# A change to a kernel

A Trainium2 kernel in raw Bass. Each change is traced through the code before it is run; then its result is given, and at the end why.

## The inputs

From the reference program:

~~~python
D_MODEL = 1024
BATCH = 1
SEQ = 128
DEPTH = 2
DEC_BATCH = 1
DEC_SEQ = 256
PAST_LEN = 128
GRID_W = 64
CHUNK = 128
Q_BLOCK = 128
SGU_GROUPS = 4
SGU_WIDTH = 256
MLA_HEADS = 4
MLA_Q_LORA = 256
MLA_KV_LORA = 128
MLA_NOPE = 64
MLA_ROPE = 32
MLA_V = 64
NA_HEADS = 4
NA_HEAD_DIM = 64
NA_WIN_ROWS = 8
NA_WIN_COLS = 16
DIFF_HEADS = 4
DIFF_QK_DIM = 64
DIFF_V_DIM = 2 * DIFF_QK_DIM
N_BRANCHES = 4
PEER_HEADS = 8
PEER_N_KEYS = 128
PEER_N_EXPERTS = PEER_N_KEYS * PEER_N_KEYS
PEER_KEY_DIM = 256
PEER_TOPK = 16
PEER_TOKEN_BLOCK = 128
ROPE_THETA = 10000.0
LN_EPS = 1e-6
NEG_BIG = -1e30
DEEPNORM_ALPHA = (2 * DEPTH) ** 0.25
DEEPNORM_BETA = (8 * DEPTH) ** -0.25
SPLITS = (SGU_WIDTH, SGU_WIDTH,
          MLA_Q_LORA, MLA_KV_LORA, MLA_ROPE,
          NA_HEADS * NA_HEAD_DIM, NA_HEADS * NA_HEAD_DIM, NA_HEADS * NA_HEAD_DIM,
          DIFF_HEADS * 2 * DIFF_QK_DIM, DIFF_HEADS * 2 * DIFF_QK_DIM, DIFF_HEADS * DIFF_V_DIM)
IN_WIDTH = sum(SPLITS)
~~~

The reference program's inputs, by name, type and shape:

~~~text
x_prompt: float32 [1, 128, 1024]
x_sample: float32 [1, 256, 1024]
cache_mla_ckv: float32 [1, 2, 128, 128]
cache_mla_krope: float32 [1, 2, 128, 32]
cache_na_k: float32 [1, 2, 128, 4, 64]
cache_na_v: float32 [1, 2, 128, 4, 64]
cache_diff_k: float32 [1, 2, 128, 4, 128]
cache_diff_v: float32 [1, 2, 128, 4, 128]
c: float32 [1, 1024]
c_ctx: float32 [1024]
w_mod: float32 [2, 1024, 6144]
b_mod: float32 [2, 6144]
w_in: float32 [2, 1024, 3232]
sgu_norm_g: float32 [2, 256]
sgu_w: float32 [2, 4, 128, 128]
sgu_b: float32 [2, 4, 128]
mla_q_norm_g: float32 [2, 256]
mla_w_uq: float32 [2, 256, 384]
mla_kv_norm_g: float32 [2, 128]
mla_w_ukv: float32 [2, 128, 512]
na_rpb: float32 [2, 4, 15, 31]
diff_lambda_q1: float32 [2, 64]
diff_lambda_k1: float32 [2, 64]
diff_lambda_q2: float32 [2, 64]
diff_lambda_k2: float32 [2, 64]
diff_norm_g: float32 [2, 128]
w_branch_a: float32 [2, 256, 1024]
w_branch_b: float32 [2, 256, 1024]
w_branch_c: float32 [2, 256, 1024]
w_branch_d: float32 [2, 512, 1024]
w_gate: float32 [2, 1024, 4096]
b_gate: float32 [2, 4096]
w_out: float32 [2, 1024, 1024]
ln1_g: float32 [2, 1024]
ln1_b: float32 [2, 1024]
peer_w_q: float32 [2, 1024, 2048]
peer_subkeys: float32 [2, 8, 2, 128, 128]
peer_u: float32 [2, 16384, 1024]
peer_v: float32 [2, 16384, 1024]
ln2_g: float32 [2, 1024]
ln2_b: float32 [2, 1024]
~~~

## The kernel

This version passes the check below. Parts that the changes do not touch are left out, as marked.

~~~python
from contextlib import ExitStack
import math
import numpy as np
import concourse.bass as bass
from concourse import mybir
F32 = mybir.dt.float32
I32 = mybir.dt.int32
U32 = mybir.dt.uint32
ALU = mybir.AluOpType
ACT = mybir.ActivationFunctionType
AX = mybir.AxisListType
P = 128
D = 1024
KD = D // P
DEPTH = 2
NT = 3
GRID_W = 64
EPS = 1e-6
ALPHA = (2 * DEPTH) ** 0.25
HEADS = 4
NOPE, ROPE, MV = 64, 32, 64
MQK = NOPE + ROPE
NA_D = 64
DQK, DV = 64, 128
PH, TOPK, NKEYS = 8, 16, 128
NEXP = NKEYS * NKEYS
KSEL = PH * TOPK
# ... lines 28 to 30 left out
AU, AV, CQ, CKV, KR, NQ, NK, NV, DQ, DK, DVO = 0, 256, 512, 768, 896, 928, 1184, 1440, 1696, 2208, 2720
C_CKV, C_KR, C_NK, C_NV, C_DK, C_DV, C_W = 0, 128, 160, 416, 672, 1184, 1696
OUT_A, OUT_B, OUT_C, OUT_D = 0, 256, 512, 768
R_SG, R_KVG, R_DG, R_LAM, R_L1G, R_W = 0, 256, 384, 512, 768, 2816
C_BM, C_BG, C_SB, C_QG, C_LI, C_LO, C_L2, COLS = 0, 48, 80, 84, 86, 88, 89, 105
# ... lines 36 to 39 left out
B_NQ, B_NK, B_DQ, B_DK, TT_BLOCKS = 3, 5, 7, 11, 15
TT_SRC = [[CQ, CQ + 128, CKV], [NQ, NQ + 128, NK, NK + 128],
          [DQ + 128 * i for i in range(4)], [DK + 128 * i for i in range(4)]]
# ... lines 43 to 48 stand in the diff
STAGES = [(0, (0,)), (0, (1, 2)), (1, (0,)), (1, (1, 2))]
LATENT, CONTEXT = (1, 3), (0, 2)
# ... lines 51 to 117 stand in the diff
    shape[axis] = n
    return ap.broadcast_to(shape)
def heads_of(m):
    return [(i, kind, h) for kind in "BCD" for i in range(len(STAGES[m][1])) for h in range(HEADS)]
def head_step(m, w):
    heads = heads_of(m)
    scores = [("s", m, w, n) for n in range(2 if heads[w][1] == "D" else 1)] if w < len(heads) else []
    pt = [("pt", m, w - HEAD_LAG)] if 0 <= w - HEAD_LAG < len(heads) else []
    o = [("o", m, w - HEAD_LAG - 1)] if w > HEAD_LAG else []
    return scores, pt + o
def branch_items(m, b):
    ot = [("ot", m, b, k) for k in range(BRANCH_K[b])]
    out = []
    for half in range(2):
        gates = [("gate", m, b, 4 * half + n) for n in range(4)]
# ... lines 133 to 144 left out
    per = len(heads) // 3
# ... lines 146 to 148 left out
        scores, rest = head_step(m, w)
# ... lines 150 to 173 left out
def stage_items(m):
    l, tiles = STAGES[m]
    T = len(tiles)
# ... lines 177 to 198 left out
    out += [("h2", m, i, q) for i in range(T) for q in range(2)]
    for c in range(16):
        out.append(("pq", m, c))
# ... lines 202 to 209 stand in the diff
    def proj(j):
        return [("proj", 1, j, i) for i in range(len(latent))]
    begin = [("begin", 1)] + [("hT", 1, i, q) for i in range(len(latent)) for q in range(2)]
# ... lines 213 to 215 left out
    first = stages[0].index(("topk", 0, 0, 1, 0))
# ... lines 217 to 219 left out
    rest = proj(5) + proj(6) + mod_items(0, [10]) + mod_items(0, [11]) + gates_first(1)
    step = -(-len(late) // len(rest))
# ... lines 222 to 226 left out
WORK = work()
PLACE = {x: n for n, x in enumerate(WORK)}
def cost(x):
    T = len(STAGES[x[1]][1])
    return {"mod": 7, "modt": 1, "macc": 6, "hT": 1, "proj": 7, "norms": 12 * T, "gate": 1.8 * T, "sgu": 1, "tt": 1,
            "mq": 2, "kv": 1, "mqt": 1, "mkt": 1, "s": 1.5, "pt": 1, "o": 1, "ot": 1, "br": 0.6 * T, "outs": 8, "gb": 1.5,
            "mix": 7, "ln1": 9, "h2T": 2, "h2": 1, "pq": 1.8 * T, "ps": 1, "topk": 12 / HEAD_GROUPS}.get(x[0], 0)
def deal(first, last, steps):
    total = sum(cost(x) for x in WORK[first:last])
    out, done, n = [], 0.0, first
    for i in range(len(steps)):
        while n < last and done < total * (i + 1) / len(steps):
            done += cost(WORK[n])
# ... lines 240 to 299 stand in the diff
        for _i in range(len(STAGES[_x[1]][1])):
            _made += 1
            XN_NO["hT", _x[1], _i] = _made
# ... lines 303 to 311 stand in the diff
        return "av"[x[3] % 2]
    if kind == "pq":
        return "av"[x[2] % 2]
    if kind in ("mod", "modt"):
        return "a" if x[3] or x[2] >= 10 else "v"
    if kind == "tt":
        return "v" if x[3] == 0 else "a"
    if kind == "s":
# ... lines 320 to 326 stand in the diff
EVAC_COUNT = []
_seen = {"v": 0, "a": 0, "p": 0}
# ... lines 329 to 335 left out
C_HEADS = [x for x in ROWS if heads_of(x[0])[x[1]][1] == "C" and x[0] in LATENT]
SLOTS = []
for _x in WORK:
# ... lines 339 to 374 left out
    m, T = s[1], len(STAGES[s[1]][1])
# ... lines 376 to 384 left out
        of = BRANCH_K[s[2]] // 2
# ... lines 386 to 402 left out
class Views:
    def __init__(self, work, words, T, base):
# ... lines 405 to 407 left out
        at = [base]
# ... lines 409 to 414 left out
        self.T, self.N, self.blocks = T, N, blocks
        self.hT = region(take(KD * N), KD * N).rearrange("p (k n) -> p k n", k=KD)
        po = take(T * IN_W)
        self.proj = region(po, T * IN_W).rearrange("p (t n) -> p t n", t=T)
        to = take(TT_BLOCKS * keys)
# ... lines 420 to 434 left out
        if latent:
# ... lines 436 to 439 left out
            extra = take(2 * 384)
            self.PB = [self.proj[:, r // 2, DQ + 384 * (r % 2):DQ + 384 * (r % 2) + 384] for r in range(4)]
# ... lines 442 to 448 stand in the diff
            self.modacc = region(take(1024), 1024).rearrange("p (c n) -> p c n", c=2)
            o = take(10 * P)
# ... lines 451 to 458 left out
        self.ln1 = region(po + D, 2 * D)
        self.qT = region(po, 16 * N).rearrange("p (c n) -> p c n", c=16)
        end = po + 16 * N
# ... lines 462 to 464 left out
        self.S = [region(scores + 2048 * i, 2048).rearrange("p (c n) -> p c n", c=16) for i in range(T)]
# ... lines 466 to 469 left out
        self.sel = region(small + 640, 256).rearrange("p (r n) -> p r n", r=2)
        self.end = at[0]
        assert latent or base or self.end <= MORE_AT
M_WORDS = 25952
HEAD_BASE = 10560
def build(nc, a, outs):
    with ExitStack() as ctx:
        def sb(name, words, dt=F32):
            return ctx.enter_context(nc.sbuf_tensor(name, [P, words], dt))
        def sem(name):
            return ctx.enter_context(nc.semaphore(name))
        x = sb("x", NT * D)[:, :].rearrange("p (t d) -> p t d", t=NT)
        rows = sb("rows", R_L1G)
        cols = sb("cols", DEPTH * COLS)[:, :].rearrange("p (l n) -> p l n", l=DEPTH)
# ... lines 484 to 489 left out
        work = sb("work", M_WORDS)
        i16 = sb("i16", 256, U32)[:, :].rearrange("p (c k) -> p c k", c=16)
        bi = sb("bi", 256, U32)[:, :].rearrange("p (r n) -> p r n", r=2)
# ... lines 493 to 517 stand in the diff
                return wring[:, p * W_SLOT:p * W_SLOT + width]
            return ring[:, (p - W_RING) * W_SLOT:(p - W_RING) * W_SLOT + width]
        def h2_of(t):
            return h2a[:, :] if t == 0 else VIEW[LATENT[0]].h2[:, t - 1, :]
        setup_loaded, silu_done = sem("setup_loaded"), sem("silu_done")
        psum_full, dve_evac, act_evac, probs_ready = sem("psum_full"), sem("dve_evac"), sem("act_evac"), sem("probs_ready")
        w_ready = [sem(f"w_ready{i}") for i in range(HEAD_SLOTS)]
        part_used = sem("part_used")
        rows_in, cache_in, bias_in, ln1_in = (sem(n) for n in ("rows_in", "cache_in", "bias_in", "ln1_in"))
        stored, y_stored = sem("stored"), sem("y_stored")
        dve_step = sem("dve_step")
        macc_ready, xn_ready, norms_ready, new_ready, kb_ready = (
            sem(n) for n in ("macc_ready", "xn_ready", "norms_ready", "new_ready", "kb_ready"))
        cols_ready = sem("cols_ready")
        lam_in, lam_out, sq_in, sq_out, psq_in, psq_out = (sem(n) for n in ("lam_in", "lam_out", "sq_in", "sq_out", "psq_in", "psq_out"))
# ... lines 533 to 542 stand in the diff
            eng.wait_ge(psum_full, INDEX[name] + 1)
        def evacuated(eng, name):
            n = INDEX[name]
            eng.wait_ge({"v": dve_evac, "a": act_evac, "p": probs_ready}[EVAC_BY[n]], probs_count(name) if EVAC_BY[n] == "p" else EVAC_COUNT[n])
# ... lines 547 to 555 left out
        with nc.Block() as block:
            @block.sync
            def _(sp):
                for t in range(NT):
                    src = a["x_prompt"][0] if t == 0 else a["x_sample"][0, (t - 1) * P:t * P, :]
                    sp.dma_start(x[:, t, :], src).then_inc(setup_loaded, 16)
# ... lines 562 to 565 left out
                for n, s in enumerate(SLOTS):
                    if W_BEFORE[n] is not None:
# ... lines 568 to 570 left out
                        elif before[0] == "mod" and mod_by_vector(before[2], before[3]):
                            sp.wait_ge(macc_ready, before[3] - 3)
# ... lines 573 to 575 left out
                    l, key = (s[2], (s[0],) + s[3:]) if s[0] == "mod" else (STAGES[s[1]][0], (s[0],) + s[2:])
                    sp.dma_start(weights(n, width), a["wpack"][l, PACK_OF[key], :, 0:width]).then_inc(w_ready[W_PLACE[n]], 16)
                for n, (l, t) in enumerate(EXPERT_TILES):
                    if l == DEPTH - 1:
                        sp.wait_ge(x_ready, n + 1)
                        sp.dma_start(outs[0][0] if t == 0 else outs[1][0, (t - 1) * P:t * P, :], x[:, t, :]).then_inc(y_stored, 16)
                sp.wait_ge(y_stored, 16 * NT)
                sp.wait_ge(stored, 16 * 6 * DEPTH)
            @block.tensor
            def _(pe):
                pe.wait_ge(setup_loaded, 16 * 7)
                pe.wait_ge(silu_done, 1)
                def slot(s, k):
                    n = SLOT_OF[s]
                    pe.wait_ge(w_ready[W_PLACE[n]], 16 * W_USE[n])
                    return weights(n, slot_width(s)).rearrange("p (k n) -> p k n", k=k)
                def room(name):
# ... lines 593 to 617 stand in the diff
                        out = room(it)
                        if kind == "fg":
# ... lines 620 to 624 left out
                        last.then_inc(psum_full, 1)
                for it in PROGRAM:
# ... lines 627 to 631 left out
                    l, tiles = STAGES[m]
                    T, N = v.T, v.N
# ... lines 634 to 815 left out
                            last = nc.tensor.matmul(out[:, 0:P if what == "D" else 64], v.PT[w % 2][:, b, :], val,
                                                    start=(b == 0), stop=(b == v.blocks - 1))
# ... lines 818 to 836 left out
                    elif kind == "h2":
# ... lines 838 to 842 left out
                        last.then_inc(psum_full, 1)
                    elif kind == "pq":
# ... lines 845 to 849 left out
                        last.then_inc(psum_full, 1)
                    elif kind == "ps":
# ... lines 852 to 854 left out
                        if (i, q) == (0, 0):
                            all_evacuated(pe, [("pq", m, c) for c in range(16)])
                        for n in range(4):
# ... lines 858 to 863 stand in the diff
                nc.scalar.activation(silu, silu, ACT.Silu).then_inc(silu_done, 1)
                def taken(ins):
                    return ins.then_inc(act_evac, 1)
                sq, psq = [0], [0]
                def square_roots(width, scale):
                    sq[0] += 1
# ... lines 870 to 911 stand in the diff
                        nc.scalar.activation(pstat[:, 1:2], pstat[:, 0:1], ACT.Sqrt, bias=consts[:, K_EPS:K_EPS + 1]).then_inc(psq_out, 1)
                def shift_scale(it, sh, sc):
                    kind, m, i, q = it
                    l, tiles = STAGES[m]
# ... lines 916 to 923 left out
                for it in PROGRAM:
# ... lines 925 to 930 left out
                    T, N = v.T, v.N
# ... lines 932 to 940 left out
                    elif kind == "mod" and EVAC_BY[INDEX[it]] == "a":
# ... lines 942 to 944 left out
                        else:
                            act.wait_ge(experts_ready, HEAD_GROUPS * TILE_NO[(l, 0)])
                            act.wait_ge(cols_ready, DEPTH)
                        taken(nc.scalar.copy(v.modacc[0:2, it[2] % 2, :], bank(it)[0:2, :]))
                    elif kind == "modt" and EVAC_BY[INDEX[it]] == "a":
                        full(act, it)
                        j = it[2]
                        l_ = it[3]
# ... lines 953 to 956 left out
                    elif kind == "proj":
                        j, i = it[2:]
                        width = min(512, IN_W - 512 * j)
                        full(act, it)
                        taken(nc.scalar.activation(v.proj[:, i, 512 * j:512 * j + width], bank(it)[:, 0:width], ACT.Gelu if j == 0 else ACT.Copy))
                    elif kind == "norms":
                        if m in LATENT:
                            act.wait_ge(experts_ready, HEAD_GROUPS * (TILE_NO[(l, 0)] + 1))
                            if l:
                                act.wait_ge(x_ready, 3)
                            act.dma_start(v.cache, a["cache"][l]).then_inc(cache_in, 16)
                            act.dma_start(v.bias.rearrange("p t h n -> p (t h n)"), a["rpb"][l]).then_inc(bias_in, 16)
                        square_roots(3 * T, 1.0)
                        if m in CONTEXT:
# ... lines 971 to 973 left out
                            for n, (c, width) in enumerate([(CKV, 128), (KR, 32), (NK, 256), (NV, 256), (DK, 512), (DVO, 512)]):
                                act.dma_start(outs[2 + n][l], v.proj[:, 0, c:c + width]).then_inc(stored, 16)
# ... lines 976 to 1058 left out
            def _(dve):
# ... lines 1060 to 1066 left out
                def link(ins):
                    step(ins)
                    sync()
                def taken(ins):
                    return ins.then_inc(dve_evac, 1)
# ... lines 1072 to 1079 left out
                def mean_var(slot_, src, width):
                    nb = (width + 511) // 512
                    part = bn[:, 12 * (slot_ % 3):12 * (slot_ % 3) + 6 * nb]
                    for i in range(nb):
                        step(nc.vector.bn_stats(part[:, 6 * i:6 * i + 6], src[:, i * (width // nb):(i + 1) * (width // nb)]))
# ... lines 1085 to 1132 stand in the diff
                            dve.sem_inc(sums_free, 1)
                    elif kind == "fin":
# ... lines 1135 to 1143 left out
                    elif kind == "fl":
# ... lines 1145 to 1147 left out
                        if it[2] < 2:
                            ins = nc.vector.scalar_tensor_tensor(out=xs, in0=xs, scalar=pstat[:, 20:21], in1=bank(it), op0=ALU.subtract, op1=ALU.mult)
# ... lines 1150 to 1284 left out
                def top_experts(m, i, g):
# ... lines 1286 to 1325 left out
                    nc.vector.tensor_scalar(experts[:, t * KSEL + n0:t * KSEL + n0 + HG * TOPK], sel[:, 0], cols[:, l, C_LO:C_LO + 1], None, ALU.add).then_inc(experts_ready, 1)
                    dve.wait_ge(gate_exp, HEAD_GROUPS * TILE_NO[(l, t)] + g + 1)
                    link(nc.vector.tensor_reduce(stat[:, 0:HG], gt, AX.X, ALU.add))
                    link(nc.vector.reciprocal(stat[:, 32:32 + HG], stat[:, 0:HG]))
                    nc.vector.tensor_tensor(gt, gt, spread(stat[:, 32:32 + HG].unsqueeze(2), 2, TOPK), ALU.mult).then_inc(gates_ready, 1)
                    yield
                for l in range(DEPTH):
                    for lo in (8, 32):
                        c = cols[:, l, C_BM + lo:C_BM + lo + 8]
                        step(nc.vector.tensor_scalar(c, c, 1.0, None, ALU.add))
# ... lines 1336 to 1341 stand in the diff
                        expert_work(it)
                        continue
                    kind, m = it[0], it[1]
                    v = VIEW[m]
                    l, tiles = STAGES[m]
                    T, N = v.T, v.N
                    if kind == "begin":
                        if l:
                            dve.wait_ge(x_ready, max(TILE_NO[(l - 1, t)] for t in tiles) + 1)
# ... lines 1351 to 1490 left out
                    elif kind == "mix":
# ... lines 1492 to 1498 left out
                        ins = nc.vector.scalar_tensor_tensor(out=xs, in0=xs, scalar=ALPHA, in1=src, op0=ALU.mult, op1=ALU.add)
# ... lines 1500 to 1509 left out
                    elif kind == "ps" and it[3] % 2:
                        i, q = it[2:]
                        full(dve, it)
                        taken(nc.vector.tensor_copy(v.S[i][:, 4 * q:4 * q + 4, :], bank(it).rearrange("p (c n) -> p c n", n=P)))
                    elif kind == "topk":
# ... lines 1515 to 1554 stand in the diff
def shape_constants():
    c = np.zeros((P, K_W), np.float32)
# ... lines 1557 to 1565 left out
    for half, kc, ks in ((16, K_C16, K_S16), (32, K_C32, K_S32)):
        nf = half // 2
        inv = (np.float32(10000.0) ** (-np.arange(nf, dtype=np.float32) / nf)).astype(np.float32)
        row, cc = (tok // GRID_W).astype(np.float32), (tok % GRID_W).astype(np.float32)
# ... lines 1570 to 1581 left out
    for key in PACK:
        if key[0] in ("mod", "in", "out"):
# ... lines 1584 to 1600 left out
def layouts(v):
    cat = np.concatenate
# ... lines 1603 to 1609 left out
    cols = cat([colT(v["b_mod"], 48), colT(v["b_gate"], 32), v["sgu_b"].transpose(0, 2, 1), colT(v["mla_q_norm_g"], 2), fixed,
                colT(v["ln2_g"], 8), colT(v["ln2_b"], 8)], 2)
    flat = lambda w: w[0].reshape(DEPTH, P, -1)
# ... lines 1613 to 1619 left out
    out = dict(rows=rows, cols=cols, cache=cache, rpb=rpb, cond=cond, consts=shape_constants(), wpack=pack_weights(v))
    for n in ("x_prompt", "x_sample"):
# ... lines 1622 to 1628 stand in the diff
    from concourse.bass_utils import run_bass_kernel_spmd as _run
# ... lines 1630 to 1632 left out
    outs = [nc.dram_tensor(f"out_{i}", s, F32, kind="ExternalOutput").ap() for i, s in enumerate(_OUTS)]
# ... lines 1634 to 1636 left out
~~~

## The check

Each version is built for the chip and then run in the instruction-level simulator with its race detector on. The run must end, and the outputs must be finite and agree with the reference within bounds. A version can fail by a data race, a semaphore race, a deadlock, NaN or inf, wrong values, a read of memory that it has not written, or a refusal by the build. The simulator fills memory that was never written with NaN and refuses most reads of bytes that still belong to an earlier tile.

## Change 1, to the kernel above

~~~diff
--- before.py
+++ after.py
@@ -43,6 +43,7 @@
 TT_CACHE = {0: [(2, C_CKV)], 1: [(2, C_NK), (3, C_NK + 128)], 3: [(i, C_DK + 128 * i) for i in range(4)]}
 BRANCH_K = [2, 2, 2, 4]
 HEAD_LAG = 2
+GELU_LAG = 5
 P_BUFS = 6
 SMALL_UQ, SMALL_KV = 0, 1
 S_UKV, S_SW = 0, 512
@@ -51,67 +52,24 @@
 EXPERT_TILES = [(0, 0), (0, 1), (0, 2), (1, 0), (1, 1), (1, 2)]
 TILE_NO = {lt: n for n, lt in enumerate(EXPERT_TILES)}
 TILES = len(EXPERT_TILES)
-ALL_EXPERTS = KSEL * TILES
-SMALL = 8
-TIGHT, TOGETHER = (0, 3), (4, 5)
-PAIR = 2
-STEP_EXPERTS = [tuple(range(e, e + PAIR)) for e in range(0, ALL_EXPERTS, PAIR)]
-ALL_STEPS = len(STEP_EXPERTS)
-STEP_OF = {e: g for g, es in enumerate(STEP_EXPERTS) for e in es}
-FIRST_STEP = [STEP_OF[KSEL * n] for n in range(TILES)] + [ALL_STEPS]
-def done_at(apart, packed):
-    out = []
-    for g, es in enumerate(STEP_EXPERTS):
-        n = es[0] // KSEL
-        at = g + (packed if n in TOGETHER else apart)
-        out.append(max(at, out[-1] + (g == FIRST_STEP[n])) if out else at)
-    return out
-WTS_AT, DIAG_AT, SUM_AT = done_at(1, 1), done_at(3, 2), done_at(4, 2)
-PLACES = SUM_AT[-1] + 1
-def steps_at(when):
-    out = [[] for _ in range(PLACES)]
-    for p, g in enumerate(when):
-        out[g].append(p)
-    return out
-WTS_IN, DIAG_IN, SUM_IN = steps_at(WTS_AT), steps_at(DIAG_AT), steps_at(SUM_AT)
-V_LAG = 6
-U_SMALL, V_SMALL, U_MORE, V_MORE = 4, 7, 5, 5
-RINGS = U_SMALL + V_SMALL
-MORE = 5
-PACKED = RINGS // 2 + MORE
-CELLS = RINGS + 2 * MORE
+TIGHT = (0, 3)
+QUARTER = P // 4
+V_STEPS = QUARTER
+FILL = 4
+FILLS = V_STEPS // FILL
+Z_TOKENS = 2 * FILL * 4
+Z_WORDS = QUARTER * (Z_TOKENS + 1) - 1
+RINGS = 11
+MORE = 10
+CELLS = RINGS + MORE
 MORE_AT = 13184
-def row_slots():
-    slot, use, before, uses, last = {}, {}, {}, {}, {}
-    for n in range(TILES):
-        for k in range(KSEL):
-            e = KSEL * n + k
-            if n not in TOGETHER:
-                more = n not in TIGHT
-                cu, cv = k % (U_SMALL + U_MORE * more), k % (V_SMALL + V_MORE * more)
-                cu = cu if cu < U_SMALL else RINGS + cu - U_SMALL
-                cv = U_SMALL + cv if cv < V_SMALL else RINGS + U_MORE + cv - V_SMALL
-                takes = [("u", e, cu, (cu,)), ("v", e, cv, (cv,))]
-            else:
-                c = 2 * ((k + RINGS // 2) % PACKED)
-                takes = [("uv", e, CELLS + c // 2, (c, c + 1) if c < RINGS - 1 else (c + 1, c + 2))]
-            for what, e, at, cells in takes:
-                key = (what, e)
-                slot[key] = at
-                uses[at] = use[key] = uses.get(at, 0) + 1
-                before[key] = [x for i, x in enumerate(last.get(c) for c in cells) if x and x not in [last.get(c) for c in cells[:i]]]
-                for c in cells:
-                    last[c] = key
-    return slot, use, before
-ROW_SLOT, ROW_USE, ROW_BEFORE = row_slots()
-def rows_of_dot(e):
-    return ("uv" if e // KSEL in TOGETHER else "u", e)
-def rows_of_sum(e):
-    return ("uv" if e // KSEL in TOGETHER else "v", e)
+def token_of(o):
+    return QUARTER * (o % 4) + o // 4
 M_BANKS = 6
 HEAD_GROUPS = 4
 HG = PH // HEAD_GROUPS
 TOPK_PIECES = 15
+GROUP = HG * TOPK
 BEST_PIECE = 11
 def spread(ap, axis, n):
     shape = list(ap.shape)
@@ -202,8 +160,13 @@
         if m == CONTEXT[1] and c == 3:
             out += mod_items(l, [10]) + mod_items(l, [11])
     out += [("ps", m, i, q) for i in range(T) for q in range(4)]
-    out += [("topk", m, i, g, n) for i in range(T) for g in range(HEAD_GROUPS) for n in range(TOPK_PIECES)]
-    return out
+    for i in range(T):
+        for g in range(HEAD_GROUPS):
+            for n in range(TOPK_PIECES):
+                out.append(("topk", m, i, g, n))
+                if i and (g, n) == (0, 4):
+                    out.append(("xi", m, i - 1))
+    return out + [("xi", m, T - 1)]
 def work():
     stages = [stage_items(m) for m in range(len(STAGES))]
     latent = STAGES[1][1]
@@ -240,60 +203,109 @@
             n += 1
         out.append(n)
     return out
+def dots_of(n):
+    out = []
+    for k in range(KSEL):
+        out.append(("u", n, k))
+        if k % GROUP == GELU_LAG and k > GROUP:
+            out.append(("gm", n, k // GROUP - 1))
+    return out
+def turn(n):
+    return [("gm", n, HEAD_GROUPS - 1), ("xw", n), ("zf", n, 0), ("zf", n, 1)]
+def sums_of(n):
+    out = []
+    for i in range(V_STEPS):
+        b = i // FILL
+        fill = [("zf", n, b + 1)] if i % FILL == 0 and 0 < b < FILLS - 1 else []
+        out.append(fill + [("v", n, i)])
+    return out
+def finish_items(n):
+    return [("fg", n, q) for q in range(2)] + [("fin", n)] + [("fl", n, q) for q in range(4)]
+def beside(dots, sums, lag):
+    out = dots[:lag]
+    rest = dots[lag:]
+    per = -(-len(rest) // len(sums))
+    for n, x in enumerate(sums):
+        out += x + rest[per * n:per * (n + 1)]
+    return out
+def flat(groups):
+    return [x for g in groups for x in g]
+def part(first, last, share):
+    total, done = sum(cost(x) for x in WORK[first:last]), 0.0
+    for n in range(first, last):
+        done += cost(WORK[n])
+        if done >= total * share:
+            return n
+    return last
 def schedule():
-    at = [0] * PLACES
-    begin = [PLACE[("begin", m)] for m in range(4)] + [len(WORK)]
-    spare, start = 12, 4
+    at = {}
+    end = len(WORK)
+    def lay(items, first, last):
+        for x, place in zip(items, deal(first, last, items)):
+            at.setdefault(place, []).append(x)
+    def set_(items, place):
+        at.setdefault(place, []).extend(items)
     for m in CONTEXT:
-        n0 = TILE_NO[(STAGES[m][0], 0)]
-        lo = FIRST_STEP[n0]
-        body = range(lo + (start if m else 0), FIRST_STEP[n0 + 1])
-        first = begin[m + 1] if m else PLACE[("topk", m, 0, 1, 3)]
-        for n in range(lo, body.start):
-            at[n] = begin[m + 1]
-        for n, place in zip(body, deal(first, PLACE[("topk", m + 1, 0, 0, 0)], body)):
-            at[n] = place
-        first, last = PLACE[("topk", m + 1, 0, 1, 2)], begin[min(m + 3, 4)]
-        body = range(FIRST_STEP[n0 + 1], FIRST_STEP[n0 + (3 if m == 0 else 2)] - spare)
-        for n, place in zip(body, deal(first, last, body)):
-            at[n] = place
-        for n in range(body.stop, min(FIRST_STEP[n0 + 3] + start, PLACES)):
-            at[n] = last
-    assert at == sorted(at)
+        n = TILE_NO[(STAGES[m][0], 0)]
+        first = PLACE[("topk", 0, 0, 1, 3)] if m == 0 else PLACE[("begin", 3)] + 1
+        chosen = PLACE[("topk", m + 1, 0, 0, 0)]
+        half = part(first, chosen, 0.5)
+        dots = dots_of(n)
+        if m:
+            set_(finish_items(n - 1), PLACE[("begin", 3)])
+        lay(dots[8 * (m > 0):], first, half)
+        set_(turn(n), half + 2)
+        last = PLACE[("topk", m + 1, 0, 2, 0)]
+        lay(sums_list(n, True), half + 3, last)
+        if m == 0:
+            one, two = dots_of(1), dots_of(2)
+            lay(one, PLACE[("topk", 1, 0, 1, 2)], PLACE[("begin", 2)])
+            b = PLACE[("begin", 2)]
+            done = PLACE[("topk", 2, 0, 2, 0)]
+            middle = part(b, done, 0.6)
+            lay(two[:6] + turn(1) + beside(two[6:], sums_of(1), 6) + finish_items(1), b, middle)
+            lay([], middle, done)
+            set_(turn(2), middle + 2)
+            lay(flat(sums_of(2)), middle + 3, done)
+            set_(dots_of(3)[:8], done + 1)
+        else:
+            lay(dots_of(4), PLACE[("topk", 3, 0, 1, 2)], end)
+            five = dots_of(5)
+            set_(five[:6] + turn(4) + beside(five[6:], sums_of(4), 6) + finish_items(4), end)
+            set_(turn(5) + flat(sums_of(5)) + finish_items(5), end)
     return at
-def finish_items(n):
-    return [("fsum", n)] + [("fg", n, q) for q in range(2)] + [("fin", n)] + [("fl", n, q) for q in range(4)]
-FINISH_AT = {SUM_AT[FIRST_STEP[n + 1] - 1]: n for n in range(TILES)}
+def sums_list(n, finish):
+    return flat(sums_of(n)) + (finish_items(n) if finish else [])
 def program():
-    at, g, out = schedule(), 0, []
+    at, out = schedule(), []
     for place in range(len(WORK) + 1):
-        while g < len(at) and at[g] <= place:
-            out.append(("step", g))
-            if g in FINISH_AT:
-                out += finish_items(FINISH_AT[g])
-            g += 1
+        out += at.get(place, [])
         out += WORK[place:place + 1]
+    assert len(out) == len(set(out))
+    where = {x: n for n, x in enumerate(out)}
+    for n, (l, t) in enumerate(EXPERT_TILES):
+        m = [i for i, (l_, ts) in enumerate(STAGES) if l_ == l and t in ts][0]
+        i = STAGES[m][1].index(t)
+        for g in range(HEAD_GROUPS):
+            assert where["topk", m, i, g, TOPK_PIECES - 1] < where["u", n, GROUP * g]
+    assert len(out) == len(WORK) + TILES * (KSEL + HEAD_GROUPS + 1 + FILLS + V_STEPS + 7)
     return out
 PROGRAM = program()
-LATENT_SHARE = {"proj": (1, 1), "mix": (1, 1), "pq": (1, 1), "gate": (1, 1), "br": (1, 1), "ps": (1, 1), "h2": (1, 1),
-                "s": (2, 3), "pt": (2, 3), "o": (2, 3), "ot": (2, 3), "tt": (2, 3), "kv": (2, 3), "mqt": (2, 3), "mkt": (2, 3)}
-def vector_sums():
-    at, out = schedule(), []
-    for e in range(ALL_EXPERTS):
-        k, place = e % KSEL, at[SUM_AT[STEP_OF[e]]]
-        x = WORK[place] if place < len(WORK) else ("end", -1)
-        n, of = LATENT_SHARE.get(x[0], (0, 1)) if x[1] in LATENT else (0, 1) if x[0] in ("topk", "norms", "ln1") else (1, 4)
-        out.append(SMALL <= k and (k + 1) * n // of > k * n // of)
-    return out
-VECTOR_SUM = vector_sums()
-def by_vector(e):
-    return VECTOR_SUM[e]
-SUM_NO, _sums = [], {True: 0, False: 0}
-for _e in range(ALL_EXPERTS):
-    SUM_NO.append(_sums[by_vector(_e)])
-    _sums[by_vector(_e)] += 1
-def sums_before(e, vector):
-    return sum(by_vector(i) == vector for i in range(e))
+ASKS = []
+for _x in PROGRAM:
+    if _x[0] == "u":
+        ASKS.append(_x)
+    elif _x[0] == "v":
+        ASKS += [("v", _x[1], 4 * _x[2] + _c) for _c in range(4)]
+def row_cells():
+    cell, use, before, uses, last, when = {}, {}, {}, [0] * CELLS, [None] * CELLS, [-1] * CELLS
+    for at, key in enumerate(ASKS):
+        c = min(range(RINGS if key[1] in TIGHT else CELLS), key=lambda i: when[i])
+        uses[c] += 1
+        cell[key], use[key], before[key] = c, uses[c], last[c]
+        last[c], when[c] = key, at
+    return cell, use, before
+ROW_CELL, ROW_USE, ROW_BEFORE = row_cells()
 XN_NO, _made = {}, 0
 for _x in WORK:
     if _x[0] == "begin":
@@ -303,9 +315,9 @@
     elif _x[0] == "ln1":
         _made += 1
         XN_NO["h2T", _x[1], _x[2]] = _made
-EXPERT_WORK = ("step", "fsum", "fg", "fin", "fl")
+EXPERT_WORK = ("u", "gm", "xw", "zf", "v", "fg", "fin", "fl")
 FIXED_BY = {"proj": "a", "gate": "a", "sgu": "v", "mq": "v", "kv": "a", "mqt": "v", "mkt": "a", "pt": "a", "ot": "a",
-            "gb": "a", "o": "v", "br": "v", "mix": "v", "fg": "a", "fl": "v"}
+            "gb": "a", "o": "v", "br": "v", "mix": "v", "fg": "a", "fl": "v", "xi": "v", "xw": "a"}
 def evacuator(x):
     kind = x[0]
     if kind in ("hT", "h2T", "h2", "ps"):
@@ -320,7 +332,7 @@
         i, what, h = heads_of(x[1])[x[2]]
         return "v" if what == "C" and x[1] in LATENT else "p"
     return FIXED_BY[kind]
-NO_PSUM = ("begin", "macc", "norms", "outs", "ln1_rows", "ln1", "topk", "step", "fsum", "fin")
+NO_PSUM = ("begin", "macc", "norms", "outs", "ln1_rows", "ln1", "topk", "u", "gm", "zf", "v", "fin")
 ITEMS = [x for x in PROGRAM if x[0] not in NO_PSUM]
 INDEX = {x: n for n, x in enumerate(ITEMS)}
 EVAC_BY = [evacuator(x) for x in ITEMS]
@@ -442,7 +454,7 @@
             self.PB += [region(extra + 384 * r, 384) for r in range(2)]
             self.PT = [region(co + o, 384).rearrange("p (b n) -> p b n", b=3) for o in (0, C_DK)]
             bo = take(2048)
-            assert bo >= MORE_AT + 2 * MORE * D and to + T * D <= HEAD_BASE
+            assert bo >= MORE_AT + MORE * D and to + T * D <= HEAD_BASE
             self.bias = region(bo, 2048).rearrange("p (t h n) -> p t h n", t=2, h=HEADS)
             self.h2 = region(bo, 2048).rearrange("p (t d) -> p t d", t=2)
         else:
@@ -493,25 +505,19 @@
         gates = sb("gates", NT * KSEL)
         experts = sb("experts", NT * KSEL, I32)
         h2a = sb("h2a", D)
-        acc = sb("acc", D)
-        wdiag = sb("wdiag", SMALL * P)[:, :].rearrange("p (j n) -> p j n", j=SMALL)
-        dots = sb("dots", SMALL)
-        acts = sb("acts", SMALL)
-        wts = sb("wts", SMALL)
+        acc = sb("acc", D // 2)
+        v_experts = sb("v_experts", NT * P, I32)
+        dots = sb("dots", KSEL)
+        wts = sb("wts", P)
+        z = sb("z", Z_WORDS)
         ring = sb("ring", RINGS * D)
         psum = ctx.enter_context(nc.psum_tensor("psum", [P, 8, 512], F32))
         ident = consts[:, K_ID:K_ID + P]
         ones = consts[:, K_ON:K_ON + 1]
         VIEW = [Views(work, M_WORDS, len(tiles), 0 if m else HEAD_BASE) for m, (_, tiles) in enumerate(STAGES)]
-        def pair_of_rows(key):
-            c = 2 * (ROW_SLOT[key] - CELLS) * D
-            return ring[:, c:c + 2 * D] if c + 2 * D <= RINGS * D else work[:, MORE_AT + c - 2 * (RINGS // 2) * D:MORE_AT + c - 2 * (RINGS // 2) * D + 2 * D]
-        def row(what, e):
-            if e // KSEL not in TOGETHER:
-                c = ROW_SLOT[(what, e)] * D
-                return ring[:, c:c + D] if c < RINGS * D else work[:, MORE_AT + c - RINGS * D:MORE_AT + c - RINGS * D + D]
-            both = pair_of_rows(("uv", e))
-            return both[:, 0:D] if what == "u" else both[:, D:2 * D]
+        def row(key):
+            c = ROW_CELL[key] * D
+            return ring[:, c:c + D] if c < RINGS * D else work[:, MORE_AT + c - RINGS * D:MORE_AT + c - RINGS * D + D]
         def weights(n, width):
             p = W_PLACE[n]
             if p < W_RING:
@@ -533,10 +539,9 @@
         negmax_ready, weights_ready = sem("negmax_ready"), sem("weights_ready")
         outs_ready, merge_done, x_ready = sem("outs_ready"), sem("merge_done"), sem("x_ready")
         best_ready, gate_exp, gates_ready, experts_ready = (sem(n) for n in ("best_ready", "gate_exp", "gates_ready", "experts_ready"))
-        got = [sem(f"got{i}") for i in range(CELLS + PACKED)]
-        dots_ready, gelu_ready, wts_ready, diags_made, rows_added, rows_acc = (
-            sem(n) for n in ("dots_ready", "gelu_ready", "wts_ready", "diags_made", "rows_added", "rows_acc"))
-        sums_ready, sums_free = sem("sums_ready"), sem("sums_free")
+        got = [sem(f"got{i}") for i in range(CELLS)]
+        dots_ready, gelu_ready, wts_ready, z_clear, z_filled, rows_added, sums_scaled, sums_free = (
+            sem(n) for n in ("dots_ready", "gelu_ready", "wts_ready", "z_clear", "z_filled", "rows_added", "sums_scaled", "sums_free"))
         def bank(name):
             return psum[:, INDEX[name] % M_BANKS, :]
         def full(eng, name):
@@ -593,25 +598,30 @@
                     if INDEX[name] >= M_BANKS:
                         evacuated(pe, ITEMS[INDEX[name] - M_BANKS])
                     return bank(name)
-                def expert_step(g):
-                    for e in [e for p in SUM_IN[g] for e in STEP_EXPERTS[p] if not by_vector(e)]:
-                        if e % KSEL == 0 and e:
-                            pe.wait_ge(sums_free, e // KSEL)
-                        pe.wait_ge(got[ROW_SLOT[rows_of_sum(e)]], 16 * ROW_USE[rows_of_sum(e)])
-                        pe.wait_ge(diags_made, SUM_NO[e] + 1)
-                        for q in range(2):
-                            last = nc.tensor.matmul(psum[:, 6 + q, :], wdiag[:, SUM_NO[e] % SMALL, :], row("v", e)[:, 512 * q:512 * (q + 1)],
-                                                    start=(e % KSEL == 0), stop=False)
-                        last.then_inc(rows_added, 1)
+                def add_rows(n, i):
+                    if i == 0 and n:
+                        pe.wait_ge(sums_free, n)
+                    if i % FILL == 0:
+                        pe.wait_ge(z_filled, FILLS * n + i // FILL + 1)
+                    for c in range(4):
+                        key = ("v", n, 4 * i + c)
+                        pe.wait_ge(got[ROW_CELL[key]], 16 * ROW_USE[key])
+                    for q in range(2):
+                        for c in range(4):
+                            o = 4 * i + c
+                            at = QUARTER * (o % Z_TOKENS + 1) - 1 - i
+                            last = nc.tensor.matmul(psum[QUARTER * c:QUARTER * (c + 1), 6 + q, :], z[:, at:at + QUARTER],
+                                                    row(("v", n, o))[:, 512 * q:512 * (q + 1)], start=(i == 0), stop=(i == V_STEPS - 1))
+                    last.then_inc(rows_added, 1)
                 def expert_work(it):
                     kind, n = it[0:2]
-                    if kind == "step":
-                        expert_step(n)
-                    elif kind == "fsum":
-                        pe.wait_ge(rows_acc, sums_before(KSEL * (n + 1), True))
-                        for q in range(2):
-                            last = nc.tensor.matmul(psum[:, 6 + q, :], ident, acc[:, 512 * q:512 * (q + 1)], start=False, stop=True)
-                        last.then_inc(sums_ready, 1)
+                    if kind == "v":
+                        add_rows(n, it[2])
+                    elif kind == "xw":
+                        l, t = EXPERT_TILES[n]
+                        out = room(it)
+                        pe.wait_ge(wts_ready, HEAD_GROUPS * (n + 1))
+                        nc.tensor.transpose(out[:, 0:P], gates[:, t * KSEL:(t + 1) * KSEL], ident).then_inc(psum_full, 1)
                     elif kind in ("fg", "fl"):
                         l, t = EXPERT_TILES[n]
                         q = it[2]
@@ -858,6 +868,10 @@
                             c = 4 * q + n
                             last = nc.tensor.matmul(out[:, n * P:(n + 1) * P], v.qT[:, c, i * P:(i + 1) * P], sub[:, c % 8, :], start=True, stop=True)
                         last.then_inc(psum_full, 1)
+                    elif kind == "xi":
+                        out = room(it)
+                        pe.wait_ge(experts_ready, HEAD_GROUPS * (TILE_NO[(l, tiles[it[2]])] + 1))
+                        nc.tensor.transpose(out[:, 0:P], v.sel[:, 0, :], ident).then_inc(psum_full, 1)
             @block.scalar
             def _(act):
                 act.wait_ge(setup_loaded, 16 * 7)
@@ -870,42 +884,36 @@
                     act.wait_ge(sq_in, sq[0])
                     nc.scalar.activation(stat[:, 16:16 + width], stat[:, 0:width], ACT.Sqrt,
                                          bias=consts[:, K_EPS:K_EPS + 1], scale=scale).then_inc(sq_out, 1)
-                def expert_step(g):
-                    for p in WTS_IN[g]:
-                        es = STEP_EXPERTS[p]
-                        act.wait_ge(dots_ready, es[-1] + 1)
-                        s = es[0] % SMALL
-                        nc.scalar.activation(acts[:, s:s + len(es)], dots[:, s:s + len(es)], ACT.Gelu).then_inc(gelu_ready, 1)
-                    for p in DIAG_IN[g]:
-                        act.wait_ge(wts_ready, p + 1)
-                        for e in STEP_EXPERTS[p]:
-                            if by_vector(e):
-                                continue
-                            d = SUM_NO[e]
-                            if d >= SMALL:
-                                act.wait_ge(rows_added, d - SMALL + 1)
-                            nc.scalar.activation(wdiag[:, d % SMALL, :], ident, ACT.Identity, scale=wts[:, e % SMALL:e % SMALL + 1])\
-                                .then_inc(diags_made, 1)
-                    for p in WTS_IN[g]:
-                        es = STEP_EXPERTS[p]
-                        act.wait_ge(gelu_ready, p + 1)
-                        act.wait_ge(gates_ready, es[0] // (HG * TOPK) + 1)
-                        if es[0] >= SMALL and sums_before(es[-1] + 1 - SMALL, True):
-                            act.wait_ge(rows_acc, sums_before(es[-1] + 1 - SMALL, True))
-                        for e in es:
-                            s, tk = e % SMALL, EXPERT_TILES[e // KSEL][1] * KSEL + e % KSEL
-                            last = nc.scalar.activation(wts[:, s:s + 1], acts[:, s:s + 1], ACT.Identity, scale=gates[:, tk:tk + 1])
-                        last.then_inc(wts_ready, 1)
                 def expert_work(it):
                     kind, n = it[0:2]
-                    if kind == "step":
-                        expert_step(n)
+                    if kind == "u" and it[2] % GROUP == GROUP - 1:
+                        g = it[2] // GROUP
+                        act.wait_ge(dots_ready, KSEL * n + it[2] + 1)
+                        d = dots[:, g * GROUP:(g + 1) * GROUP]
+                        nc.scalar.activation(d, d, ACT.Gelu).then_inc(gelu_ready, 1)
+                    elif kind == "xw":
+                        full(act, it)
+                        if n:
+                            act.wait_ge(z_filled, FILLS * n)
+                        taken(nc.scalar.copy(wts[:, :], bank(it)[:, 0:P]))
+                    elif kind == "zf":
+                        b = it[2]
+                        if b == 0:
+                            evacuated(act, ("xw", n))
+                            if n == 0:
+                                act.wait_ge(z_clear, 1)
+                        if FILLS * n + b >= 2:
+                            act.wait_ge(rows_added, FILL * (FILLS * n + b - 1))
+                        at = QUARTER - 1 + P * FILL * (b % 2)
+                        dst = z[:, at:at + P * FILL].rearrange("p (i c s) -> p i c s", i=FILL, c=4)[:, :, :, 0]
+                        src = wts[:, :].rearrange("p (c i) -> p i c", c=4)[:, FILL * b:FILL * (b + 1), :]
+                        nc.scalar.copy(dst, src).then_inc(z_filled, 1)
                     elif kind == "fg":
                         q = it[2]
-                        if q == 0:
-                            act.wait_ge(sums_ready, n + 1)
+                        if 2 * n + q:
+                            act.wait_ge(sums_scaled, 2 * n + q)
                         full(act, it)
-                        taken(nc.scalar.copy(acc[:, 512 * q:512 * (q + 1)], bank(it)))
+                        taken(nc.scalar.copy(acc[:, :], bank(it)))
                     elif kind == "fin":
                         psq[0] += 1
                         act.wait_ge(psq_in, psq[0])
@@ -1085,48 +1093,41 @@
                     sync()
                     link(nc.vector.bn_aggr(bn[:, 36 + 2 * slot_:38 + 2 * slot_], part))
                     step(nc.vector.tensor_copy(stat[:, slot_:slot_ + 1], bn[:, 37 + 2 * slot_:38 + 2 * slot_]))
-                def expert_step(g):
-                    for e in [e for p in SUM_IN[g] for e in STEP_EXPERTS[p] if by_vector(e)]:
-                        add_row(e)
-                    if g < ALL_STEPS:
-                        n = STEP_EXPERTS[g][0] // KSEL
-                        l, t = EXPERT_TILES[n]
-                        if g == FIRST_STEP[n]:
-                            m = [n_ for n_, (l_, ts) in enumerate(STAGES) if l_ == l and t in ts][0]
-                            evacuated(dve, ("h2", m, STAGES[m][1].index(t), 0))
-                            evacuated(dve, ("h2", m, STAGES[m][1].index(t), 1))
-                        if STEP_EXPERTS[g][-1] >= SMALL:
-                            dve.wait_ge(gelu_ready, STEP_OF[STEP_EXPERTS[g][-1] - SMALL] + 1)
-                        for e in STEP_EXPERTS[g]:
-                            u, key = row("u", e), rows_of_dot(e)
-                            dve.wait_ge(got[ROW_SLOT[key]], 16 * ROW_USE[key])
-                            nc.vector.tensor_tensor_reduce(u, u, h2_of(t), 1.0, 0.0, ALU.mult, ALU.add,
-                                                           dots[:, e % SMALL:e % SMALL + 1]).then_inc(dots_ready, 1)
-                def add_row(e):
-                    n, w, v_row = e // KSEL, wts[:, e % SMALL:e % SMALL + 1], row("v", e)
-                    dve.wait_ge(wts_ready, STEP_OF[e] + 1)
-                    dve.wait_ge(got[ROW_SLOT[rows_of_sum(e)]], 16 * ROW_USE[rows_of_sum(e)])
-                    if SUM_NO[e] == sums_before(KSEL * n, True):
-                        if n:
-                            dve.wait_ge(sums_ready, n)
-                        ins = nc.vector.tensor_scalar(acc[:, :], v_row, w, None, ALU.mult)
-                    else:
-                        dve.wait_ge(rows_acc, SUM_NO[e])
-                        ins = nc.vector.scalar_tensor_tensor(out=acc[:, :], in0=v_row, scalar=w, in1=acc[:, :], op0=ALU.mult, op1=ALU.add)
-                    ins.then_inc(rows_acc, 1)
+                def dot(n, k):
+                    l, t = EXPERT_TILES[n]
+                    if k == 0:
+                        m = [n_ for n_, (l_, ts) in enumerate(STAGES) if l_ == l and t in ts][0]
+                        evacuated(dve, ("h2", m, STAGES[m][1].index(t), 0))
+                        evacuated(dve, ("h2", m, STAGES[m][1].index(t), 1))
+                    if k % GROUP == 0 and n:
+                        dve.wait_ge(wts_ready, HEAD_GROUPS * (n - 1) + k // GROUP + 1)
+                    key = ("u", n, k)
+                    dve.wait_ge(got[ROW_CELL[key]], 16 * ROW_USE[key])
+                    nc.vector.tensor_tensor_reduce(row(key), row(key), h2_of(t), 1.0, 0.0, ALU.mult, ALU.add,
+                                                   dots[:, k:k + 1]).then_inc(dots_ready, 1)
+                def weigh(n, g):
+                    t = EXPERT_TILES[n][1]
+                    gt = gates[:, t * KSEL + g * GROUP:t * KSEL + (g + 1) * GROUP]
+                    dve.wait_ge(gates_ready, HEAD_GROUPS * n + g + 1)
+                    dve.wait_ge(gelu_ready, HEAD_GROUPS * n + g + 1)
+                    nc.vector.tensor_tensor(gt, gt, dots[:, g * GROUP:(g + 1) * GROUP], ALU.mult).then_inc(wts_ready, 1)
                 def expert_work(it):
                     kind, n = it[0:2]
-                    if kind == "step":
-                        expert_step(n)
+                    if kind == "u":
+                        dot(n, it[2])
+                        return
+                    if kind == "gm":
+                        weigh(n, it[2])
                         return
                     l, t = EXPERT_TILES[n]
                     xt = x[:, t, :]
                     if kind == "fg":
                         q = it[2]
                         if q == 0:
-                            dve.wait_ge(sums_ready, n + 1)
+                            dve.wait_ge(rows_added, V_STEPS * (n + 1))
                         evacuated(dve, it)
-                        link(nc.vector.tensor_tensor(psum[:, 6 + q, :], psum[:, 6 + q, :], acc[:, 512 * q:512 * (q + 1)], ALU.mult))
+                        nc.vector.tensor_tensor(psum[:, 6 + q, :], psum[:, 6 + q, :], acc[:, :], ALU.mult).then_inc(sums_scaled, 1)
+                        dve.wait_ge(sums_scaled, 2 * n + q + 1)
                         xs = x[:, t, 512 * q:512 * (q + 1)]
                         link(nc.vector.scalar_tensor_tensor(out=xs, in0=xs, scalar=ALPHA, in1=psum[:, 6 + q, :], op0=ALU.mult, op1=ALU.add))
                         if q:
@@ -1336,6 +1337,7 @@
                     c = cols[:, l, C_BG:C_BG + 32]
                     nc.vector.tensor_scalar(c, c, 0.5, None, ALU.mult).then_inc(cols_ready, 1)
                 sync()
+                nc.vector.memset(z[:, :], 0.0).then_inc(z_clear, 1)
                 choosing = {}
                 for it in PROGRAM:
                     if it[0] in EXPERT_WORK:
@@ -1515,40 +1517,33 @@
                         if it[4] == 0:
                             choosing[it[1:4]] = top_experts(*it[1:4])
                         next(choosing[it[1:4]])
+                    elif kind == "xi":
+                        t = tiles[it[2]]
+                        full(dve, it)
+                        taken(nc.vector.tensor_scalar(v_experts[:, t * P:(t + 1) * P], bank(it)[:, 0:P], cols[:, l, C_LO:C_LO + 1], None, ALU.add))
             @block.gpsimd
             def _(pool):
                 pool.wait_ge(setup_loaded, 16 * 7)
-                def ask(what, e):
-                    key = (what, e)
-                    for was, b in ROW_BEFORE[key]:
+                for key in ASKS:
+                    what, n, j = key
+                    l, t = EXPERT_TILES[n]
+                    m = [n_ for n_, (l_, ts) in enumerate(STAGES) if l_ == l and t in ts][0]
+                    if what == "u":
+                        if j % GROUP == 0:
+                            pool.wait_ge(experts_ready, HEAD_GROUPS * n + j // GROUP + 1)
+                        index = experts[:, t * KSEL + j:t * KSEL + j + 1]
+                    else:
+                        if j == 0:
+                            evacuated(pool, ("xi", m, STAGES[m][1].index(t)))
+                        index = v_experts[:, t * P + token_of(j):t * P + token_of(j) + 1]
+                    if ROW_BEFORE[key]:
+                        was, b, i = ROW_BEFORE[key]
                         if was == "u":
-                            pool.wait_ge(dots_ready, b + 1)
+                            pool.wait_ge(dots_ready, KSEL * b + i + 1)
                         else:
-                            pool.wait_ge(rows_acc if by_vector(b) else rows_added, SUM_NO[b] + 1)
-                    at = EXPERT_TILES[e // KSEL][1] * KSEL + e % KSEL
-                    index = bass.IndirectOffsetOnAxis(ap=experts[:, at:at + 1], axis=0)
-                    if what == "uv":
-                        dst, table = pair_of_rows(key), a["peer_uv"]
-                    else:
-                        dst, table = row(what, e), a["peer_" + what]
-                    pool.indirect_dma_start(dst, None, table, index).then_inc(got[ROW_SLOT[key]], 16)
-                v_next = 0
-                for n in range(TILES):
-                    if n and n - 1 in TIGHT:
-                        for e in range(v_next, KSEL * n):
-                            ask("v", e)
-                        v_next = KSEL * n
-                    for k in range(KSEL):
-                        e = KSEL * n + k
-                        if k % (HG * TOPK) == 0:
-                            pool.wait_ge(experts_ready, e // (HG * TOPK) + 1)
-                        if n in TOGETHER:
-                            ask("uv", e)
-                            continue
-                        ask("u", e)
-                        if e - V_LAG >= v_next:
-                            ask("v", v_next)
-                            v_next += 1
+                            pool.wait_ge(rows_added, V_STEPS * b + i // 4 + 1)
+                    pool.indirect_dma_start(row(key), None, a["peer_" + what],
+                                            bass.IndirectOffsetOnAxis(ap=index, axis=0)).then_inc(got[ROW_CELL[key]], 16)
 _OUTS = [(1, 128, 1024), (1, 256, 1024), (2, 128, 128), (2, 128, 32), (2, 128, 256), (2, 128, 256), (2, 128, 512), (2, 128, 512)]
 _SHAPES = [(1, 128, 1024), (1, 256, 1024), (1, 2, 128, 128), (1, 2, 128, 32), (1, 2, 128, 4, 64), (1, 2, 128, 4, 64),
            (1, 2, 128, 4, 128), (1, 2, 128, 4, 128)]
@@ -1622,7 +1617,6 @@
         out[n] = v[n]
     for n in ("u", "v"):
         out["peer_" + n] = v["peer_" + n].reshape(DEPTH * NEXP, D)
-    out["peer_uv"] = cat([out["peer_u"], out["peer_v"]], 1)
     return {n: np.ascontiguousarray(w) for n, w in out.items()}
 def kernel(**inputs):
     import concourse.bacc as _bacc
~~~

### Trace

1. Hunks in order.
   - Constants: the old step tables go. QUARTER=32, V_STEPS=32, FILL=4, FILLS=8, Z_TOKENS=32 and Z_WORDS=1055 arrive, with cells 11+10.
   - `stage_items` gains `xi`. `schedule` and `program` are rewritten. `ASKS` and `row_cells` replace the row slots. Evacuator tables gain `xi`:"v" and `xw`:"a".
   - Buffers: `acc` 512, `v_experts`, `dots` 128, `wts` 128 and `z` 1055. `wdiag` and `acts` go.
   - Semaphores: `got` 21, plus `z_clear`, `z_filled`, `sums_scaled`. `diags_made`, `rows_acc` and `sums_ready` go.
   - PE: `add_rows` into banks 6 and 7, plus transposes `xw` and `xi`. ACT: group Gelu, `wts` copy, z fill. DVE: `dot`, `weigh`, `fg`, memset, `xi`. Pool: one loop over ASKS. `peer_uv` goes.

2. Algebra of the V sum. Token for o=4i+c is `32*(o%4)+o//4` = 32c+i. The gather puts expert k of that token on partition k, the output is quadrant c, and the wanted row is i. The window starts at 32(s+1)-1-i with s=o%32, so column 31+32s sits at position i. The neighbouring filled columns sit at i-32 and i+32, outside 0..31. Trips: o=0 gives at=31; o=31 (i=7) gives 1016..1047; o=127 (i=31) gives 992..1023. All lie below 1055.

3. Fill. Batch b starts at 31 or 543, length 512, and 543+512=1055 exactly. Stride 32 gives slot 16(b%2)+4i'+c, equal to o%32. The source column c*32+i comes from `wts[k, token]`, the transpose of gates. Values agree.

4. Does a fill overwrite a column PE still needs? Fill B waits `rows_added >= 4*(8n+B-1)`. For n=0, B=2 that is 4, rows i=0..3, the users of half 0. For n=1, B=0 it is 28; B=1 is 32. For B=7, n=0 it is 24, and its item stands before v at i=24, so PE can reach it. Even by bounding range, half 0 writes 31..511 while half 1 windows start at 515 or later; half 1 writes begin at 543 while half 0 windows end at 539. No overlap. The memset reaches PE through `z_clear`, ACT and `z_filled`.

5. Are four column tiles in one bank safe with `start=(i == 0)` in each? The Trainium skill's PSUM page makes the clear cover bank times written quadrants, so c=1 leaves c=0 alone. Starts 0/32/64/96 are legal column tiles, and 512 fp32 fills one bank. `sums_free` n guards the next tile's start.

6. Item counts: gm appears at k=37, 69, 101 and once in `turn`; zf is 2+6=8; finish is 7. The length assertion holds. Tile 3 is split at 8, before any gm, so nothing is lost. Per tile the order is dots, turn, sums, finish. Tile 2's sums follow finish(1), tile 3's follow finish(2) at begin(3), and tiles 4 and 5 are serial at the end.

7. Does `where[topk] < where[u]` hold? Tile 1: 131 items over about 103 topk pieces. u 32 lands about 26 pieces after the start, and its group ends 12 after. u 64 lands at about 51 against 27, u 96 at about 76 against 42. Tile 4 has the same form.

8. `dots` reuse: tile n+1 group g waits `wts_ready >= 4(n)+g+1` in tile-n terms, the count of weigh(n,g). For u(2,0) that is 5, raised by gm(1,0), which precedes it in the program. Gelu waits 128n+k+1, weigh waits `gelu_ready` and `gates_ready`, and `xw` waits 4(n+1). Same-engine read-after-write is covered by semaphores.

9. Can the row cells deadlock? A cell's previous key lies at least 11 asks back, so it is never inside the same group of four. Its consumer stands earlier in PROGRAM. Waits are `dots_ready` 128b+i+1 or `rows_added` 32b+i//4+1. Each cell has its own `got`, at 16 per use, so one DMA is in flight per semaphore. TIGHT tiles take cells 0..10 only. The work cells span 13184..23424, as before.

10. `acc` at half width: ACT waits `sums_scaled >= 2n+q`, and DVE raises it after each multiply. For n=0, q=1 that is 1. DVE waits `rows_added` 32(n+1) before touching banks 6 and 7, so PE and DVE do not collide there. The removed `sums_ready` and `rows_acc` waits guarded vector sums that no longer exist.

11. `xi`: PE reads `v.sel[:, 0, :]` after `experts_ready` 4(n+1). DVE adds C_LO while evacuating PSUM to int32, a legal operand set. Could the next tile's topk overwrite sel first? DVE handles `xi` after piece 4 and waits `psum_full`; the piece writing sel is among lines left out, with experts produced in the last pieces. Pool waits the evacuation before v j=0, and `xi` precedes those rows in PROGRAM.

12. Who else overwrites sel once `experts_ready` is raised? ACT evacuations later in PROGRAM wait a larger `psum_full`, which PE raises only after `xi`. The exception is the `norms` DMA of cache and bias in stage 1, which waits only `experts_ready` 4. If `xi` of stage 0 is the last item before `norms`, and the cache overlaps stage 0's sel, the two are unordered. The interleave in `work` and the cache address are both left out, so this is open. In stage 3 the `x_ready` 3 wait covers it.

13. Weights borrow `ring` early. Pool can now fill eleven cells at `experts_ready` 1, where before only four went at once. The end of that weight use is in left-out lines; topk already depends on earlier PE items. SBUF growth is -512-1024+120-8+120+384+1055 = 135 words, 540 bytes; the total cannot be formed. Semaphores shrink.

14. Weighing: no printed line yields a certain fault. The riskiest new access is the `xi` read of sel against reuse of the work area. Later evacuations are closed by `psum_full` order, and the cache DMA is the remaining doubt. A pass is the forecast, with a data race the likeliest alternative.

Verdict before the run: it passes the check (chance of passing: 74 in 100).

### Result

The version failed with a data race.

~~~text
RaceCondition: Single-core race (core 0)
READ(work) without proper synchronization with prior op WRITE(work) that updates cache_in to 16, but this READ only waited on cache_in >= 0. The prior op is SDMA packets on HWDGE queue of Activation (qActDynamicHW) engines 0,1,2,3,4,5,6,7,8,9,10,11,12,13,14,15 (#8 on engine 0).
Prior Instruction I-9361 : ACT DMACopy wait:S[experts_ready]>=4 out=[dt.float32@work_set+17600:[[25952, 128], [1, 1696]]] in=[dt.float32@in_cache_set:[[1696, 128], [1, 1696]]] queue=qActDynamicHW mode=Copy oob_is_err=True cce_op=AluOpType.bypass single_packet=False ant_dge_precooked=True  update:S[cache_in]+=16
Current Instruction I-2457 :  PE Matmult wait:S[experts_ready]>=4 out=[dt.float32@psum_set+1024:[[4096, 128], [1, 128]]] in=[dt.float32@consts_set:[[594, 128], [1, 128]], dt.float32@work_set+18368:[[25952, 128], [1, 128]]] start_tensor_calc=True stop_tensor_calc=True is_transpose=True tile_size=(128, 128) tile_position=(0, 0)  update:S[psum_full]++1
~~~

## Trying a fix

Step 12 found it: the cache DMA at `work` 17600..19295, held only by `experts_ready` 4, covers the `sel` that PE's `xi` transpose reads at 18368. The DMA must wait for that read; ACT's `psum_full` wait, just before the cache and bias DMAs, supplies it.

~~~diff
--- before.py
+++ after.py
@@ -973,4 +973,5 @@
                             if l:
                                 act.wait_ge(x_ready, 3)
+                            full(act, ("xi", m - 1, 0))
                             act.dma_start(v.cache, a["cache"][l]).then_inc(cache_in, 16)
                             act.dma_start(v.bias.rearrange("p t h n -> p (t h n)"), a["rpb"][l]).then_inc(bias_in, 16)
~~~

The transpose raises `psum_full` on completion, so both DMAs now follow the read of `sel`, also in stage 3. No buffer or semaphore is added. A deadlock would need `xi` of the context stage to stand after the latent `norms` in PROGRAM; the left-out interleave likely puts it before. The larger doubt is a second fault that the first race hid, since the rows, fills and waits of this large change were never run to the end. Chance of passing: 77 in 100.

The patched version passed the check.

The first message reports that nothing orders PE's read of `sel` against the cache DMA without this wait. The patched run shows that the wait removes that fault, and that neither a deadlock nor a hidden fault fails the check; it was not run on a chip. The patch cures the fault. The two DMAs give up their possible overlap with the transpose. The added wait for m = 3 was not tested alone. The forecast's placing of `xi` before `norms` rests on left-out lines.

## Why change 1 failed

The Trainium skill's architecture page gives the rule: engines run in parallel, and only a semaphore orders them. Before the change, DVE's own add was the last reader of sel in the printed lines and raised `experts_ready`, so that count was enough.

A chip could be harmed too. If the DMA lands first, `v_experts` can hold cache floats turned into row numbers, and the V gather then fetches wrong rows or goes out of range (not run).

The trace in hindsight. Step 12 reached the right pair but left it open, and step 14 still forecast a pass. The printed code argued for the overlap: a wait on the previous stage's experts in front of a write to `v.cache` and `v.bias` is most likely there to protect memory that the selection uses.

Step 12 also says "In stage 3 the `x_ready` 3 wait covers it". The step gives no ground for that, and the printed lines do not settle it. `x_ready` 3 counts the finished layer 0 tiles, while `("xi", 2, 0)` belongs to tile 3 and waits for `experts_ready` 16. `schedule` puts `finish_items(2)`, which complete the third tile, at `PLACE[("begin", 3)]`. The count would therefore cover the transpose if `("xi", 2, 0)` stands before `("begin", 3)` in `WORK`; the lines of `work` that decide this are left out. The patched version names the transpose for m = 3 as well, so its order no longer rests on that placing.

Step 10 says that the removed `sums_ready` and `rows_acc` waits guarded vector sums that no longer exist. That is too narrow. DVE's `sums_ready` wait in `fg` also kept it off banks 6 and 7 until PE's sums there were complete. That need remains, and the wait on `rows_added`, which the same step names, now meets it.

To carry over. When a change adds a reader of a buffer after the semaphore that used to mark its last use, find every wait on that count that guards an overwrite of the memory, DMAs on other queues included, and check that it, or another wait on the same path, covers the new reader.
